# A change to a kernel

A Trainium2 kernel in raw Bass. Each change is traced through the code before it is run; then its result is given, and at the end why.

## The inputs

From the reference program:

~~~python
D_MODEL = 2048
BATCH = 1
SEQ = 512
DEPTH = 1
CHUNK = 64
EPS = 1e-6
SSM_WIDTH = D_MODEL // 4
SSM_GROUP = 16
SSM_GROUPS = SSM_WIDTH // SSM_GROUP
SSM_STATE = 64
MLSTM_WIDTH = D_MODEL - SSM_WIDTH
MLSTM_HEADS = 4
MLSTM_HEAD_DIM = MLSTM_WIDTH // MLSTM_HEADS
CONV_WIDTH = 4
PEER_HEADS = 8
PEER_QUERY_DIM = 256
PEER_NKEYS = 128
PEER_TOPK = 16
PEER_EXPERTS = PEER_NKEYS * PEER_NKEYS
PEER_TOKEN_BLOCK = 128
IN_SPLITS = (SSM_WIDTH, MLSTM_WIDTH, MLSTM_WIDTH, MLSTM_HEADS, MLSTM_HEADS, D_MODEL, D_MODEL)
IN_WIDTH = sum(IN_SPLITS)
IN_OFFSETS = tuple(int(o) for o in np.cumsum(IN_SPLITS)[:-1])
kernel_name = 'hybrid_s5_mlstm_peer_block'
~~~

The reference program's inputs, by name, type and shape:

~~~text
x: float32 [1, 512, 2048]
norm1_g: float32 [1, 2048]
w_in: float32 [1, 2048, 7688]
lam_re: float32 [1, 32, 64]
lam_im: float32 [1, 32, 64]
log_dt: float32 [1, 32]
b_re: float32 [1, 32, 64, 16]
b_im: float32 [1, 32, 64, 16]
c_re: float32 [1, 32, 16, 64]
c_im: float32 [1, 32, 16, 64]
d_skip: float32 [1, 512]
w_glu: float32 [1, 512, 4096]
conv_w: float32 [1, 4, 1536]
conv_b: float32 [1, 1536]
w_q: float32 [1, 4, 384, 384]
w_k: float32 [1, 4, 384, 384]
w_v: float32 [1, 4, 384, 384]
b_i: float32 [1, 4]
b_f: float32 [1, 4]
mh_gain: float32 [1, 1536]
mlstm_skip: float32 [1, 1536]
w_mlstm_out: float32 [1, 1536, 2048]
w_out: float32 [1, 2048, 2048]
norm2_g: float32 [1, 2048]
w_query: float32 [1, 2048, 2048]
key1: float32 [1, 8, 128, 128]
key2: float32 [1, 8, 128, 128]
expert_u: float32 [1, 16384, 2048]
expert_v: float32 [1, 16384, 2048]
norm_f_g: float32 [2048]
~~~

## The kernel

This version passes the check below. Parts that the changes do not touch are left out, as marked.

~~~python
from contextlib import ExitStack
import numpy as np
import concourse.bass as bass
from concourse import mybir
ALU = mybir.AluOpType
ACT = mybir.ActivationFunctionType
AX_X = mybir.AxisListType.X
F32 = mybir.dt.float32
F32R = mybir.dt.float32r
I32 = mybir.dt.int32
U32 = mybir.dt.uint32
P = 128
T = 512
D = 2048
KC = D // P
SSM_W, ML_W, HEADS, HD = 512, 1536, 4, 384
SC, MC, HC = SSM_W // P, ML_W // P, HD // P
TB = T // P
STATE, GROUP, GROUPS = 64, 16, 32
PH, NKEY, TOPK = 8, 128, 16
EPS = 1e-6
UNIT = 2048
U_SSM, U_XM, U_Z, U_GA, U_GB = 0, 4, 16, 28, 44
U_GLU, U_QKV, U_YB, U_WO = 60, 68, 76, 92
U_HEAD = 108
U_FILL = U_HEAD + 6 * PH
U_HOT = U_FILL + 4
GROUPS_E = 32
TD = T - P
BLOCKS = TD // 32
N_UP = 4 * GROUPS_E
N_FILL, N_HOT = 4 * PH, 4 * PH + 4
N_PLAIN = N_HOT + 4 * BLOCKS
U_PLAIN = U_HOT + 4 * BLOCKS
U_DOWN = U_FILL + N_UP - N_FILL
EARLY = GROUPS_E
U_PAIR = U_DOWN + 4 * (EARLY - 1)
N_STREAM = U_PAIR + 8 * (GROUPS_E - EARLY) + 4
GROUPS_D = GROUPS_E // 2
SLOTS = PH * TOPK
FIN_V = 11
TE = TD - P
G1 = 9
G2 = GROUPS_D - G1
J1 = 8 * G1
FIRST_COPIES = N_PLAIN // 4
BATCH1 = 32
def _counts(total, *parts):
    starts, at = [], 0
    for size, times in parts:
        for _ in range(times):
            starts.append((at, min(size, total - at)))
            at += starts[-1][1]
    assert at == total, at
    return starts
SLOTS1 = _counts(SLOTS, (3, N_UP - N_PLAIN - 8 + 4), (2, 4))
# ... lines 57 to 63 stand in the diff
    return 16 * sum(size for _, size in ALL_BATCHES[b % 2:b + 1:2])
def _batch_of(batches, s):
    return next(b for b, (s0, size) in enumerate(batches) if s0 <= s < s0 + size)
O_GLU, O_QKV, O_YB, O_WO, O_UP = 60, 92, 132, 148, 164
V_G1, V_G2, V_GF, V_DSKIP, V_CW, V_CB, V_GAIN, V_SKIP = 0, 16, 32, 48, 52, 100, 112, 124
V_LRE, V_LIM, V_LDT, V_BI, V_BF, N_VEC = 136, 152, 168, 184, 185, 186
LOG2E, LN2_HI, LN2_LO = 1.4426950408889634, 0.693359375, -2.12194440e-4
ROUND = 12582912.0
HALF_PI = (1.5703125, 4.837512969970703125e-4, 7.54978995489188216e-8)
NEG_BIG = -3.0e38
S5_STEPS, ML_STEPS, PK_STEPS, PICK_STEPS = 99, 14, 73, 70
def build(nc, a, out_d):
    ctx = ExitStack()
    with ctx:
        base = (nc.sbuf_base + 63) // 64 * 64
        room = nc.sbuf_usable_end - base
        def S(name, shape, dt, kb):
            size = 4 * int(np.prod(shape[1:]))
            assert kb * 1024 + size <= room, (name, kb * 1024 + size, room)
            return nc.alloc_sbuf_tensor_at(name, shape, dt, offset=base + int(kb * 1024))
        def sem(name):
            return ctx.enter_context(nc.semaphore(name))
        raw = S("raw", [P, 2, UNIT], F32, 0)
        whi = S("whi", [P, 2, UNIT], F32R, 16)
        wlo = S("wlo", [P, 2, UNIT], F32R, 32)
        vec = S("vec", [P, N_VEC], F32, 202)
        ones = S("ones", [P, P], F32, 202.75)
        ones_r = S("ones_r", [P, P], F32R, 203.25)
        ident = S("ident", [P, P], F32, 203.75)
        tri = S("tri", [P, P], F32, 204.25)
        iota = S("iota", [P, P], F32, 204.75)
        rs = S("rs", [P, T], F32, 205.25)
        sq = S("sq", [P, 2, T], F32, 176)
        ms = S("ms", [P, T], F32, 180)
        nt = S("nt", [P, T], F32, 182)
        xt = S("xt", [P, 2, T], F32, 184)
        sqf = S("sqf", [P, 2, T], F32, 192)
        sq_sum = S("sq_sum", [P, T], F32, 200)
        hn_hi = S("hn_hi", [P, KC, T], F32R, 48)
        hn_lo = S("hn_lo", [P, KC, T], F32R, 80)
        x = S("x", [P, KC, T], F32, 112)
        uT = S("uT", [P, SC, T], F32, 144)
        stage = S("stage", [P, 2, T], F32, 152)
        cp = S("cp", [P, 2, 16, 32], F32, 156)
        craw = S("craw", [P, 2, 16, 32], F32, 160)
        wif = S("wif", [P, KC, 64], F32, 164)
        ust = S("ust", [P, SC, 2, T], F32R, 184)
        sk = S("sk", [P, 4, T], F32R, 144)
        b_raw = S("b_raw", [P, 4, 2, P], F32, 164)
        bk = S("bk", [P, 4, 2, P], F32R, 164)
        b_hi = S("b_hi", [P, 4, 2, P], F32R, 140)
        cc = S("cc", [P, 2, 4, 32], F32, 169)
        pc = S("pc", [P, 2, 9, 4], F32, 170)
        rc = S("rc", [P, 8], F32, 170.5)
        cw = S("cw", [P, 40, 16], F32, 171)
        stab = S("stab", [P, 2, 16, 32], F32, 160)
        ptab = S("ptab", [P, 2, 9, 16], F32, 174)
        gt = S("gt", [P, 4, T], F32, 184)
        gout = S("gout", [P, 3, T], F32, 192)
        tab = S("tab", [P, 2, 2, T], F32, 112)
        bus = S("bus", [P, 2, T], F32, 120)
        rin = S("rin", [P, 2, T], F32, 124)
        wst = S("wst", [P, 2, T], F32, 128)
        rout = S("rout", [P, 2, T], F32, 132)
        dtmp = S("dtmp", [P, 2, T], F32, 136)
        ptmp = S("ptmp", [P, 2, T], F32, 140)
        uc = S("uc", [P, T], F32, 198)
        xcs = S("xcs", [P, 2, 2, T], F32R, 120)
        xms = S("xms", [P, 2, 2, T], F32R, 132)
        cv = S("cv", [P, 2, T], F32, 128)
        y_hi = S("y_hi", [P, SC, T], F32R, 176)
        y_lo = S("y_lo", [P, SC, T], F32R, 184)
        sgt = S("sgt", [P, 2, T], F32, 112)
        vt = S("vt", [P, 2, T], F32, 116)
        sa = S("sa", [P, 2, T], F32, 132)
        xc_hi = S("xc_hi", [P, MC, T], F32R, 48)
        xc_lo = S("xc_lo", [P, MC, T], F32R, 72)
        q_hi = S("q_hi", [P, HC, T], F32R, 96)
        q_lo = S("q_lo", [P, HC, T], F32R, 102)
        k_hi = S("k_hi", [P, HC, T], F32R, 108)
# ... lines 144 to 206 left out
        idx_f = S("idx_f", [P, 4, SLOTS], F32, 88)
        tok = S("tok", [P, 1], F32, 90)
        idx_v = S("idx_v", [P, 4, SLOTS], U32, 92)
        idx_e = S("idx_e", [P, SLOTS], U32, 94)
        gate3 = S("gate3", [P, SLOTS], F32, 94.5)
        el = S("el", [P, SLOTS], F32, 95)
        ac = S("ac", [P, SLOTS], F32, 95.5)
# ... lines 214 to 219 left out
        idx_v1 = S("idx_v1", [P, SLOTS], U32, 90.5)
        idx_e1 = S("idx_e1", [P, SLOTS], U32, 91)
        gate1 = S("gate1", [P, SLOTS], F32, 91.5)
        el1 = S("el1", [P, SLOTS], F32, 88)
        ac1 = S("ac1", [P, SLOTS], F32, 88.5)
# ... lines 225 to 314 left out
        def _(sp):
# ... lines 316 to 346 left out
            for g in range(GROUPS_D - 1):
                for v in range(8):
# ... lines 349 to 354 left out
                    if v % 2 == 1 and g + 2 < GROUPS_D:
                        sp.wait_ge(gated_done, 8 * g + 8 + v)
                        nb = (BLOCKS if g + 2 >= G1 else TE // 32) // 4
# ... lines 358 to 361 left out
                    nt_ = TD if g + 1 >= G1 else TE
# ... lines 363 to 376 left out
        def _(pool):
# ... lines 378 to 535 left out
                pool.tensor_tensor(wlo[:, nk, :], raw[:, nk, :], whi[:, nk, :].bitcast(F32), ALU.subtract)\
                    .then_inc(lo_done, 1)
            pool.wait_ge(proj_free, O_UP)
            pool.dma_start(h2_d, h2[:]).then_inc(h2_copied, 16)
            pool.wait_ge(khi_done, 1)
            pool.wait_ge(lo_done, U_HEAD + 4)
            pool.tensor_tensor(key_lo, key_raw[:], key_hi.bitcast(F32), ALU.subtract).then_inc(klo_done, 1)
            def indices(hd):
                for r in range(2):
                    pool.wait_ge(eq_done, 2 * hd + r + 1)
                    for tb in range(TB):
                        e = eqs[r][:, tb * TOPK:(tb + 1) * TOPK, :]
                        last = pool.tensor_tensor(
                            e, e, i12[:, r, tb, :].unsqueeze(1).to_broadcast([P, TOPK, TOPK]), ALU.mult)
                    last.then_inc(eqm_done, 1)
            def head_lo(hd, units):
                for n in units:
                    next_lo(U_HEAD // 2 + 3 * hd + n // 2, n % 2)
            head_lo(0, range(3, 6))
            with pool.Fori(1, PH) as hd:
                head_lo(hd, (0, 1))
                indices(hd - 1)
                head_lo(hd, (2, 3, 4, 5))
            next_lo(U_FILL // 2, 0)
            indices(PH - 1)
            for jj in (1, 2, 3):
                next_lo((U_FILL + jj) // 2, jj % 2)
            ups_flat = up_d.rearrange("n p (t o) -> (n p t) o", o=1)
            ups1_flat = up1_d[0:J1].rearrange("n p (t o) -> (n p t) o", o=1)
            gg_src = g_d.rearrange("n i (g j) t -> g i n (j t)", j=8)
            def activation1(s):
                if s >= SLOTS:
                    return
                b = _batch_of(BATCHES1, s)
                if b >= 2 and s == BATCHES1[b][0]:
                    pool.wait_ge(ac_done, b - 1)
                pool.indirect_dma_start(el1[:, s:s + 1], None, ups1_flat,
                                        bass.IndirectOffsetOnAxis(ap=idx_e1[:, s:s + 1], axis=0))\
                    .then_inc(el_in[b % 2], 16)
            def rows1(s):
                if s >= 4:
                    pool.wait_ge(acc_done, s - 3)
                pool.indirect_dma_start(gv1[s % 4][:], None, ev_d,
                                        bass.IndirectOffsetOnAxis(ap=idx_v1[:, s:s + 1], axis=0),
                                        bounds_check=J1 * P - 1, oob_is_err=False).then_inc(gv_in[s % 4], 16)
            pool.wait_ge(small_done, 2)
            for k in range(2):
                pool.wait_ge(up_out[k], _up_count(J1 // 2))
            for s in range(2 * BATCH1):
                activation1(s)
            pool.wait_ge(hot_used, 8 + 16 * BLOCKS)
            for b in range(2):
                pool.wait_ge(gst_out[b], 16 * (BLOCKS // 2))
            pool.wait_ge(ev_out, 16 * N_UP)
            for s in range(4):
                rows1(s)
            pool.dma_start(gg[:, 0, 0:TE // 32, :], gg_src[0][:, 0:TE // 32, :]).then_inc(g_in, 16)
            for s in range(4, SLOTS):
                rows1(s)
                activation1(s - 4 + 2 * BATCH1)
            pool.wait_ge(acc_done, SLOTS)
            def load_residual(q):
                pool.dma_start(h2[:, 4 * q:4 * q + 4, :], h2_d[:, 4 * q:4 * q + 4, :]).then_inc(h2_copied, 16)
            pool.wait_ge(proj_done, O_UP + N_UP)
            def activation(s):
                if s >= SLOTS:
                    return
                b = _batch_of(SLOTS2, s)
                if s == SLOTS2[b][0]:
                    pool.wait_ge(ac_done, NB1 + b - 1)
                pool.indirect_dma_start(el[:, s:s + 1], None, ups_flat,
                                        bass.IndirectOffsetOnAxis(ap=idx_e[:, s:s + 1], axis=0))\
                    .then_inc(el_in[(NB1 + b) % 2], 16)
            def rows(s):
                if s >= 3:
                    pool.wait_ge(acc_done, SLOTS + s - 2)
                pool.indirect_dma_start(gv[s % 3][:], None, ev_d,
                                        bass.IndirectOffsetOnAxis(ap=idx_v[:, 0, s:s + 1], axis=0))\
                    .then_inc(gv_in[s % 3], 16)
            for s in range(3):
# ... lines 616 to 622 stand in the diff
                rows(s)
                activation(s - 3 + lead)
                if s >= 12 and s % 8 == 4 and s < 44:
                    load_residual((s - 12) // 8)
            pool.wait_ge(gated_done, N_UP)
            pool.memset(sq_sum[:], 0.0).then_inc(qsum_done, 1)
            for d in range(KC - 4):
                add_square(1, d, sqf, d % 2)
            pool.wait_ge(small_done, 3)
            for d in range(FIN_V, KC):
                pool.wait_ge(hg_done, d - FIN_V + 1)
                pool.tensor_tensor(fin[:, d, :], hg[:, d - FIN_V, :], rs[:], ALU.mult).then_inc(finp_done, 1)
        @block.scalar
        def _(act):
            def met():
                act.wait_ge(const_done, 4)
            def split_hi(m, k, free=None):
                act.wait_ge(raw_in[k], 16 * m + 16)
                if free is not None:
                    act.wait_ge(*free)
                act.activation(whi[:, k, :], raw[:, k, :], ACT.Copy).then_inc(hi_done, 1)
            def next_hi(m, k, free):
                nm, nk = (m, 1) if k == 0 else (m + 1, 0)
                split_hi(nm, nk, free)
            def root(r):
                act.wait_ge(ms_done, r + 1)
                act.activation(rs[:], ms[:], ACT.Abs_reciprocal_sqrt).then_inc(rt_done, 1)
            act.wait_ge(const_done, 4)
            act.activation(ones_r[:], ones[:], ACT.Copy).then_inc(const_done, 1)
            g1 = vec[:, V_G1:V_G1 + KC]
            act.wait_ge(vec_in, 16)
            for d in range(KC):
                p = d // 2
                if d % 4 == 0:
                    act.wait_ge(x_in[d // 4], 16)
                act.activation(hn_hi[:, d, :], x[:, d, :], ACT.Copy, scale=g1[:, d:d + 1]).then_inc(ahi_done, 1)
                if p >= 2 and d % 2 == 0:
                    act.wait_ge(ssq_done, 2 * p - 2)
                act.activation((sq, sqf)[p % 2][:, d % 2, :], x[:, d, :], ACT.Square).then_inc(sq_done, 1)
                if d == 3:
                    split_hi(0, 0)
            split_hi(0, 1)
            root(0)
            split_hi(1, 0, (proj_done, 1))
            split_hi(1, 1, (proj_done, 2))
            split_hi(2, 0, (proj_done, 3))
            for d in range(KC):
                act.wait_ge(xn_done, d + 1)
                if d < KC - 1:
                    act.wait_ge(u3_done, d + 1)
                else:
                    act.wait_ge(proj_done, SC)
                act.activation(hn_hi[:, d, :], x[:, d, :], ACT.Copy).then_inc(ahi_done, 1)
            act.wait_ge(proj_free, SC)
            def spilled(m, k, func):
                next_hi(m, k, (proj_done, 2 * m + k))
                act.wait_ge(proj_done, 2 * m + k + 1)
                act.wait_ge(stage_out[k], 16 * (m - U_Z // 2))
                act.activation(stage[:, k, :], mm[k][:], func).then_inc(proj_free, 1)
                act.wait_ge(proj_free, 2 * m + k + 1)
                act.dma_start(spill[2 * m + k - U_Z], stage[:, k, :]).then_inc(stage_out[k], 16)
            def conv_high(n, k):
                act.wait_ge(cv_done, n + 1)
                act.activation(cv[:, k, :], cv[:, k, :], ACT.Silu).then_inc(silu_done, 1)
                met()
                act.wait_ge(silu_done, n + 1)
                act.wait_ge(xc_out[k], 16 * (n // 2))
                act.activation(xcs[:, k, 0, :], cv[:, k, :], ACT.Copy).then_inc(xchi_done, 1)
            def mlstm_tile(m, k, first=False):
                n = 2 * (m - U_XM // 2) + k
                next_hi(m, k, (proj_done, 2 * m + k))
                if not first:
                    conv_high(n - 1, 1 - k)
                act.wait_ge(proj_done, 2 * m + k + 1)
                act.wait_ge(xm_out[k], 16 * (m - U_XM // 2))
                act.activation(stage[:, k, :], mm[k][:], ACT.Copy).then_inc(xmhi_done, 1)
                act.activation(xms[:, k, 0, :], mm[k][:], ACT.Copy).then_inc(proj_free, 1)
            mlstm_tile(U_XM // 2, 0, first=True)
            mlstm_tile(U_XM // 2, 1)
            with act.Fori(U_XM // 2 + 1, U_Z // 2) as m:
# ... lines 703 to 768 left out
            def head(h):
# ... lines 770 to 774 left out
                def weights(s):
                    act.wait_ge(en_done, 4 * h + s + 1)
                    act.activation(ex[:, s % 2, 0:T - P * s], ex[:, s % 2, 0:T - P * s], ACT.Exp).then_inc(ex_done, 1)
# ... lines 778 to 782 left out
                weights(0)
                qkv(5)
                weights(1)
# ... lines 786 to 790 left out
                weights(2)
# ... lines 792 to 795 left out
                weights(3)
# ... lines 797 to 897 left out
            def ups(hd, first=False):
                m = U_HEAD // 2 + 3 * hd
                for jj in range(4):
                    if jj or not first:
# ... lines 902 to 909 left out
            ups(0, first=True)
# ... lines 911 to 955 left out
            def down_hi(g, v):
                if g < G1 or (g == G1 and v == 0):
                    if 8 * g + v:
                        act.wait_ge(half_done, 8 * g + v)
                elif v % 2 == 1:
                    act.wait_ge(half_done, 8 * G1 + 4 * (g - G1) + v // 2 + 1)
                else:
                    act.wait_ge(v_done, 16 * (g - G1) + 2 * v)
                split_hi((U_DOWN + v + 1) // 2 + 4 * g, (v + 1) % 2)
            act.wait_ge(proj_done, O_UP + N_UP)
            for g in range(GROUPS_D - 1):
                for v in range(8):
                    down_hi(g, v)
                    met()
                    act_high(g % 2, v, 8 * g + 8 + v, g + 1 >= G1)
# ... lines 971 to 994 left out
        def _(dve):
# ... lines 996 to 1136 left out
            for i in range(1, 9):
                c0, s0 = ptab[:, 0, i - 1, :], ptab[:, 1, i - 1, :]
                tt(e1, c0, c0, ALU.mult)
                tt(e2, s0, s0, ALU.mult)
                tt(ptab[:, 0, i, :], e1, e2, ALU.subtract)
                stt(ptab[:, 1, i, :], c0, 2.0, s0, ALU.mult, ALU.mult)
# ... lines 1143 to 1594 left out
            step(dve.scalar_tensor_tensor(idx_e[:], idx_f[:, 0, :], float(T), tok[:].to_broadcast([P, SLOTS]),
# ... lines 1596 to 1625 left out
                    dve.tensor_tensor(part, part, bank_parts[b][:, :, 1, :].rearrange("p t j -> p j t"), ALU.add)\
                        .then_inc(gps_free, 1)
            dve.sem_inc(gps_free, 4)
            dve.wait_ge(glo_done, 1)
            dve.wait_ge(lo_done, U_HOT + 1)
            hot_rows(0, 0)
            gate_1, i_1, j_1 = (slot[:, v, TB - 2, :, :].rearrange("p h k -> p (h k)") for v in range(3))
            step(dve.tensor_scalar(tok1[:], tok[:], -float(TD), None, ALU.add))
            step(dve.tensor_scalar(idx_f[:, 3, :], j_1, float(J1 - 1), None, ALU.min))
            step(dve.scalar_tensor_tensor(idx_f[:, 0, :], idx_f[:, 3, :], float(NKEY), i_1, ALU.mult, ALU.add))
            step(dve.scalar_tensor_tensor(idx_e1[:], idx_f[:, 0, :], float(P), tok1[:].to_broadcast([P, SLOTS]),
                                          ALU.mult, ALU.add))
            row_index(idx_v1[:], i_1, j_1)
            step(dve.tensor_tensor(idx_f[:, 0, :], j_1, idx_f[:, 3, :], ALU.is_equal))
            dve.tensor_tensor(gate1[:], idx_f[:, 0, :], gate_1, ALU.mult).then_inc(small_done, 1)
            with dve.Fori(0, BLOCKS // 2 - 1) as r:
                for i in range(8):
                    m = U_HOT // 2 + 4 * r + i // 2
                    next_lo(m, i % 2)
                    hot_rows(8 * r + i + 1, (i + 1) % 2)
                    gather(8 * r + i, i // 4, i % 4)
            for i in range(8):
                r = BLOCKS // 2 - 1
                next_lo(U_HOT // 2 + 4 * r + i // 2, i % 2)
                if i < 7:
                    hot_rows(8 * r + i + 1, (i + 1) % 2)
                gather(8 * r + i, i // 4, i % 4)
            def gate(par, v, n, wide):
                nb = BLOCKS if wide else TE // 32
                g3 = gl[:, v % 2, 0:32 * nb].rearrange("p (n t) -> p n t", n=nb)
                dve.tensor_tensor(g3, g3, gg[:, par, 0:nb, :].rearrange("p n (j t) -> p n j t", j=8)[:, :, v, :],
                                  ALU.mult).then_inc(gated_done, 1)
            def act_low(par, v, n, wide):
                dst, width = (actb, TD) if wide else (acts, TE)
                dve.wait_ge(acthi_done, n + 1)
                dve.tensor_tensor(dst[:, par, 1, v, :], gl[:, v % 2, 0:width], dst[:, par, 0, v, :].bitcast(F32),
                                  ALU.subtract).then_inc(actlo_done, 1)
            def down_lo(g, v):
                split_lo((U_DOWN + v + 1) // 2 + 4 * g, (v + 1) % 2)
            def add_down(g, q):
                for b in range(4):
                    dve.wait_ge(v_done, 16 * (g - G1) + 4 * q + b + 1)
                    dve.tensor_tensor(h2[:, 4 * q + b, 0:TD], h2[:, 4 * q + b, 0:TD], vo2[q % 2][b][:, 0:TD],
                                      ALU.add).then_inc(v_free, 1)
            def add_first(q):
                dve.wait_ge(half_done, 8 * (G1 - 1) + 2 * q + 2)
                for b in range(4):
                    ins = dve.tensor_tensor(h2[:, 4 * q + b, 0:TE], h2[:, 4 * q + b, 0:TE], halves1[4 * q + b], ALU.add)
                    if b % 2 == 1:
                        ins.then_inc(v_free, 1)
            def weigh(s, early):
                buf, sum_, col_, base, nbuf = (gv1, acc1, ac1, 0, 4) if early else (gv, acc, ac, SLOTS, 3)
                dve.wait_ge(gv_in[s % nbuf], 16 * ((0 if early else SLOTS // 4) + s // nbuf + 1))
                if s == 0:
                    dve.tensor_scalar(sum_[:], buf[0][:], col_[:, 0:1], None, ALU.mult).then_inc(acc_done, 1)
                else:
                    dve.wait_ge(acc_done, base + s)
                    dve.scalar_tensor_tensor(sum_[:], buf[s % nbuf][:], col_[:, s:s + 1], sum_[:], ALU.mult, ALU.add)\
                        .then_inc(acc_done, 1)
            def weights1(b):
                s0, size = BATCHES1[b]
                dve.wait_ge(el_in[b % 2], _el_count(b))
                dve.tensor_tensor(ac1[:, s0:s0 + size], el1[:, s0:s0 + size], gate1[:, s0:s0 + size], ALU.mult)\
                    .then_inc(ac_done, 1)
                dve.wait_ge(ac_done, b + 1)
            def weights(b):
                s0, size = SLOTS2[b]
                dve.wait_ge(el_in[(NB1 + b) % 2], _el_count(NB1 + b))
                dve.tensor_tensor(ac[:, s0:s0 + size], el[:, s0:s0 + size], gate3[:, s0:s0 + size], ALU.mult)\
                    .then_inc(ac_done, 1)
                dve.wait_ge(ac_done, len(BATCHES1) + b + 1)
            def early_slots(i):
                for s in range(SLOTS1[i][0], SLOTS1[i][0] + SLOTS1[i][1]):
                    for b, (s0, _) in enumerate(BATCHES1):
                        if s == s0:
                            weights1(b)
                    weigh(s, True)
            def add_gathered(n, t0):
                for b in range(4):
                    dve.wait_ge(acct_done, 4 * n + b + 1)
# ... lines 1706 to 1712 stand in the diff
                        dve.wait_ge(gn_in, 16 + 64 * g)
                    dve.wait_ge(up_in[v % 2], 64 + 64 * g + 16 * (v // 2) + 16)
                    gate((g + 1) % 2, v, 8 * g + 8 + v, g + 1 >= G1)
                    act_low(g % 2, v, 8 * g + 8 + v, g + 1 >= G1)
                    if g == G1 and v == 3:
                        add_gathered(0, TE)
                        dve.wait_ge(acct_free, 4)
                    if v % 2 == 1 and g == G1 - 1:
                        if v == 1:
                            dve.wait_ge(h2_copied, 80)
# ... lines 1723 to 1732 stand in the diff
            for i in range(N_UP - N_PLAIN - 8):
                next_lo(U_PLAIN // 2 + i // 2, i % 2)
                early_slots(i)
            dve.wait_ge(g_in, 16)
            for v in range(8):
                next_lo(U_DOWN // 2 - 4 + v // 2, v % 2)
                dve.wait_ge(up_in[v % 2], 16 * (v // 2) + 16)
                gate(0, v, v, False)
                early_slots(N_UP - N_PLAIN - 8 + v)
                act_low(1, v, v, False)
            for g in range(GROUPS_D - 1):
                down_group(g)
            last, size = SLOTS2[-1]
            for v in range(8):
                if v < 7:
                    down_lo(GROUPS_D - 1, v)
                if v == 0:
                    weights(len(SLOTS2) - 1)
                if v < 2:
                    for s in range(last + size * v // 2, last + size * (v + 1) // 2):
                        weigh(s, False)
                if v == 3:
                    add_gathered(1, TD)
                if v % 2 == 1:
                    add_down(GROUPS_D - 1, v // 2)
            dve.wait_ge(v_free, 8 + 16 * G2)
            norm_scale(2, pv[0])
            dve.sem_inc(small_done, 1)
            step(dve.tensor_scalar(pv[1][:], rs[:], 1.0, None, ALU.mult))
            for d in range(FIN_V):
                dve.scalar_tensor_tensor(fin[:, d, :], h2[:, d, :], vec[:, V_GF + d:V_GF + d + 1], pv[1][:],
                                         ALU.mult, ALU.mult).then_inc(fin_done, 1)
        @block.tensor
        def _(pe):
            def mm3(out, lh, ll, rh, rl, start, stop):
                pe.matmul(out, lh, rh, start=start, stop=False)
                pe.matmul(out, lh, rl, start=False, stop=False)
                return pe.matmul(out, ll, rh, start=False, stop=stop)
            def w(k, c0, width=P):
                return whi[:, k, c0:c0 + width], wlo[:, k, c0:c0 + width]
            def proj(m, k, o, rh, rl, kc=KC, b=None, c0=0, wait=True):
                if wait:
                    pe.wait_ge(lo_done, 2 * m + k + 1)
                pe.wait_ge(proj_free, o - 1)
                out = mm[k if b is None else b][:]
                for d in range(kc):
                    last = mm3(out, *w(k, c0 + P * d), rh[:, d, :], rl[:, d, :], d == 0, d == kc - 1)
                last.then_inc(proj_done, 1)
            def sum_squares(r):
                pe.wait_ge(qsum_done, (KC + 1) * r)
                pe.matmul(st[:], ones[:], sq_sum[:], start=True, stop=True).then_inc(ssq_done, 1)
            pe.wait_ge(const_done, 4)
            for g in range(4):
                for p in (2 * g, 2 * g + 1):
                    pe.wait_ge(sqa_done, p + 1)
                    pe.matmul(st[:], ones[:], (sq, sqf)[p % 2][:, 0, :], start=(p == 0), stop=(p == KC // 2 - 1))\
                        .then_inc(ssq_done, 2)
                pe.wait_ge(lo_done, 1)
                for d in range(4 * g, 4 * g + 4):
                    pe.wait_ge(alo_done[d % 2], d // 2 + 1)
                    last = mm3(mm[0][:], *w(0, P * d), hn_hi[:, d, :], hn_lo[:, d, :], d == 0, d == KC - 1)
            last.then_inc(proj_done, 1)
            for nu in (1, 2):
                proj(nu // 2, nu % 2, nu, hn_hi, hn_lo)
            pe.wait_ge(lo_done, SC)
            pe.wait_ge(proj_free, SC - 2)
            for d in range(KC):
                last = mm3(mm[1][:], *w(1, P * d), hn_hi[:, d, :], hn_lo[:, d, :], d == 0, d == KC - 1)
                if d < KC - 1:
                    last.then_inc(u3_done, 1)
            last.then_inc(proj_done, 1)
            pe.wait_ge(xn_done, KC)
            pe.wait_ge(wif_in, 16)
            for d in range(KC):
                last = pe.matmul(pv[0][0:64, :], wif[:, d, :], x[:, d, :], start=(d == 0), stop=(d == KC - 1))
            last.then_inc(if_done, 1)
            for k in range(2):
                pe.wait_ge(alo_done[k], KC)
            with pe.Fori(U_XM // 2, U_GA // 2) as m:
                for k in range(2):
# ... lines 1813 to 1872 left out
            def head(h, first):
                ma = U_QKV // 2 + h
                o = O_QKV + 10 * h
                def qk(j):
                    if j < 2:
                        pe.wait_ge(proj_free, o - 2 if first else o + j - 1)
# ... lines 1879 to 1921 left out
                if not first:
# ... lines 1923 to 1931 left out
                if not first:
# ... lines 1933 to 1993 left out
            def query(hd, k, first=False):
                pe.wait_ge(lo_done, U_HEAD + 6 * hd + k + 1)
                if not first:
                    pe.wait_ge(qlo_done, 2 * hd)
                for d in range(KC):
                    if first and k == 0:
# ... lines 2000 to 2003 left out
                    if first and k == 1 and d < KC - 1:
# ... lines 2005 to 2020 left out
            query(0, 0, first=True)
            query(0, 1, first=True)
# ... lines 2023 to 2071 left out
            def down(g, v):
# ... lines 2073 to 2076 left out
                for b in range(4):
                    if h == 0:
                        pe.wait_ge(v_free, 16 * (g - G1) + 4 * q + b + 1)
# ... lines 2080 to 2088 left out
            def first_down(g, v, first=False, final=False):
# ... lines 2090 to 2093 left out
                for b in range(4):
                    if first and h == 0 and b % 2 == 0:
# ... lines 2096 to 2102 left out
            for v in range(8):
                if v == 4:
                    pe.wait_ge(proj_free, O_UP + N_UP)
                first_down(0, v, first=True)
            with pe.Fori(1, G1 - 1) as g:
                for v in range(8):
                    first_down(g, v)
            for v in range(8):
                first_down(G1 - 1, v, final=True)
            def gathered(n, sums):
                pe.wait_ge(acc_done, SLOTS * (n + 1))
# ... lines 2114 to 2119 left out
            for v in range(8):
# ... lines 2121 to 2124 left out
                down(G1, v)
            with pe.Fori(G1 + 1, GROUPS_D - 1) as g:
# ... lines 2127 to 2223 left out
~~~

## The check

Each version is built for the chip and then run in the instruction-level simulator with its race detector on. The run must end, and the outputs must be finite and agree with the reference within bounds. A version can fail by a data race, a semaphore race, a deadlock, NaN or inf, wrong values, a read of memory that it has not written, or a refusal by the build. The simulator fills memory that was never written with NaN and refuses most reads of bytes that still belong to an earlier tile.

## Change 1, to the kernel above

~~~diff
--- before.py
+++ after.py
@@ -57,7 +57,7 @@
 BATCHES1 = _counts(SLOTS, (BATCH1, SLOTS // BATCH1))
 def _up_count(pairs):
     return 16 * pairs + 16 * min(pairs, N_PLAIN // 2)
-SLOTS2 = _counts(SLOTS, (7, G1 - 1), (11, 4), (12, 2), (4, 1))
+SLOTS2 = _counts(SLOTS, (5, 1), (6, 4), (7, 4), (11, 5), (12, 1), (4, 1))
 NB1 = len(BATCHES1)
 ALL_BATCHES = BATCHES1 + SLOTS2
 def _el_count(b):
@@ -616,7 +616,7 @@
                 rows(s)
             for k in range(2):
                 pool.wait_ge(up_out[k], _up_count(N_UP // 2))
-            lead = SLOTS2[1][0] + SLOTS2[1][1]
+            lead = 2 * SLOTS2[1][1]
             for s in range(lead):
                 activation(s)
             for s in range(3, SLOTS):
@@ -1706,7 +1706,8 @@
                     dve.tensor_tensor(h2[:, 4 * b:4 * b + 4, t0:t0 + P], h2[:, 4 * b:4 * b + 4, t0:t0 + P],
                                       vo2[0][b][:].rearrange("p (d t) -> p d t", t=P), ALU.add).then_inc(acct_free, 1)
             def down_group(g):
-                s0, size = SLOTS2[g - 1] if g else (0, 0)
+                s0, size = SLOTS2[g]
+                first = 3 if g == 0 else 0
                 for v in range(8):
                     down_lo(g, v)
                     if v == 0:
@@ -1723,10 +1724,12 @@
                         add_first(v // 2)
                     if v % 2 == 1 and g >= G1:
                         add_down(g, v // 2)
-                    if v == 0 and size:
-                        weights(g - 1)
-                    for s in range(s0 + size * v // 8, s0 + size * (v + 1) // 8):
-                        weigh(s, False)
+                    if v == first:
+                        weights(g)
+                    if v >= first:
+                        k, n_ = v - first, 8 - first
+                        for s in range(s0 + size * k // n_, s0 + size * (k + 1) // n_):
+                            weigh(s, False)
             dve.tensor_scalar(zero_r[:], ident[:], 0.0, None, ALU.mult)
             for b in range(2):
                 dve.wait_ge(gst_out[b], 16 * (BLOCKS // 2))
~~~

### Trace

1. The hunks.
 - `SLOTS2` becomes sizes 5, 6×4, 7×4, 11×5, 12, 4 (it was 7×8, 11×4, 12×2, 4). This touches `el_in`, `ac_done`, `el`, `ac` and `_el_count`.
 - `lead` goes from `SLOTS2[1][0] + SLOTS2[1][1]` to `2 * SLOTS2[1][1]`. It sets the Pool order of `activation` and `rows`.
 - `down_group(g)` takes `SLOTS2[g]` instead of `SLOTS2[g - 1]`, with `first = 3` in group 0.
 - `weights(g)` runs at `v == first`, and the `weigh` calls spread over v from `first` to 7. This touches `ac`, `acc`, `gv`, `gv_in` and `acc_done`.

2. Batch totals. 5 + 24 + 28 + 55 + 12 + 4 = 128, so the assert in `_counts` holds. There are 1+4+4+5+1+1 = 16 batches. Their starts are 0, 5, 11, 17, 23, 29, 36, 43, 50, 57, 68, 79, 90, 101, 112, 124. Groups 0 to 14 (`GROUPS_D - 1` = 15) use batches 0 to 14. The tail uses `SLOTS2[-1]`, batch 15, with `weights(len(SLOTS2) - 1)`, size 4. Each batch is used exactly once.

3. Slot coverage. In group 0, n_ = 5 and size = 5, so v = 3..7 take slots 0, 1, 2, 3, 4. In group 1, size 6 over 8 steps covers 5..10. In group 14, size 12 covers 112..123. The tail gives `124 + 4*v//2`: 124, 125 at v = 0 and 126, 127 at v = 1. `weights(g)` precedes the first `weigh` of its group and ends with its own wait on `ac_done`, so the `ac` columns are complete before they are read.

4. Lead. `lead` = 2·6 = 12, but the first two batches end at slot 10, so the prologue also issues slot 11, the first of batch 2. Does that hang? `activation(11)` waits `ac_done >= NB1 + 2 - 1` = 5, with NB1 = 4, which means `weights(0)` is complete. `weights(0)` waits `el_in[0]` at 16·(32+32+5) = 1104. Slots 0..4 were issued before slot 11. Pool therefore stalls in its prologue until DVE reaches group 0, v = 3, and then goes on. The `weigh(0)` that follows needs row 0, issued earlier still. No cycle arises here.

5. Steady state, starts. Inside the loop `activation(s + 9)` follows `rows(s)`. The start of batch b waits for `weights(b-2)` after `rows(s0_b - 9)`. `weights(b-2)` needs the weighs below s0_{b-2}, hence rows below it. Two successive batches total at least 11, so those rows have been issued. For b = 3: `activation(17)` at s = 8 waits for `weights(1)`, which needs weighs 0..4 and so rows up to 4. This closes.

6. Steady state, ends. Can DVE wait at `weights(b)` for a slot that Pool holds behind a `rows` wait? The last slot e of batch b is issued after `rows(e - 9)`, which waits `acc_done >= SLOTS + e - 11`, i.e. weigh e-12 done. At `weights(b)`, weighs up to s0_b - 1 are done, so size ≤ 12 is required. The largest is batch 14: slot 123 is issued at s = 114, `rows(114)` waits SLOTS + 112, meaning weigh 111 is done, the last slot of batch 13 and of group 13. It fits with nothing to spare. With 11: batch 9, slot 67 at s = 58, needs weigh 55, below 57. Batch 15: slot 127 at s = 118 needs weigh 115, in group 14. Its start at 124, s = 115, needs `weights(13)` and weigh 112; both precede the tail.

7. Semaphore sharing on `el_in`. Batches of equal parity share one semaphore. Batch b is issued only after `ac_done` shows `weights(b-2)` finished, so increments of the later batch cannot meet the earlier wait. Batch 0 waits `ac_done` 3 and batch 1 waits 4, which are early batches 2 and 3 of the same parity. The Trainium skill's warning about two DMAs in flight on one semaphore is met: the wait is always on the full total of everything issued on it.

8. `gv` and `acc_done`. `weigh` waits `gv_in[s % 3]` at 16·(32 + s//3 + 1), and `rows(s)` reuses a buffer only after weigh s-3. The increments stay in slot order on DVE. No change of indices occurs.

9. The first write of `acc` moves from group 1 to group 0, v = 3. Could its bytes still belong to someone? Its address stands in left-out lines. The order reaching it: `gv_in[0]` comes from a DMA that Pool issued after `pool.wait_ge(proj_done, O_UP + N_UP)`, and `el_in` from one issued after `up_out[k]` at the full count. So all up projections and their spills precede the write. The buffers of the group loop (`acts`, `gl`, `gg`) stay live in later groups, when `acc` was already live before the change, so they cannot share its bytes.

10. Does the earlier stall depend on later DVE work? DVE at group 0, v = 3 needs the last up tiles out. The last pre-group `next_lo` splits unit U_DOWN, since `down_lo(0, v)` starts at U_DOWN + 1, so every up unit is split before group 0. ACT waits `proj_done` at O_UP + N_UP before its group loop. The spill code itself is left out, but no printed wait ties it to DVE past v = 3.

11. Residual loads. They are issued at s = 12, 20, 28, 36, after weighs 10, 18, 26, 34: groups 1, 3, 4, 5 (formerly 2, 3, 4, 5). DVE waits `h2_copied` 80 at group 8, v = 1, with slots below 50 weighed; row 36 needs only weigh 33 or 34. No hang. The first load moves slightly earlier. The printed user of such row space, `gv1`, is finished by `pool.wait_ge(acc_done, SLOTS)`; the place of `h2` itself stands in left-out lines.

12. Tail. PE `gathered(1)` needs `acc_done` 256, reached at tail v = 1, before `add_gathered(1, TD)` at v = 3. The operands of the moved instructions are the same tiles in the same forms.

13. Weighing. The riskiest points are the size-12 batch with lead 12, closed by `rows(114)` needing only weigh 111, and the earlier `acc` write, ordered by the `gv_in` and `el_in` waits. No printed line gives a failure, so the forecast is that the version passes, with residual doubt on unseen aliases.

Verdict before the run: it passes the check (chance of passing: 84 in 100).

### Result

The version passed the check. It also gave the right result on a Trainium2 chip.

## Why change 1 passed

A near version deadlocked:

~~~text
DeadlockException: Deadlock detected!
simulate(): machine quiescent with 7 timeline(s) still parked — deadlock:
  Core 0: DVE waits for PL, PL waits for DVE.
  The program has branches, so an instruction said to be still to come may never run.
  Core 0: DVE is stuck at I-11400 (TensorTensor, kernel.py:1694): el_in0 (Sem229) is 2048 and must be >= 2064. PL I-3455 (DMACopy, kernel.py:606) would add 16, but comes 3 instructions after I-3451, where PL is stuck.
[cut]
~~~

From that version to this one:

~~~diff
--- before.py
+++ after.py
@@ -617,5 +617,5 @@
             for k in range(2):
                 pool.wait_ge(up_out[k], _up_count(N_UP // 2))
-            lead = SLOTS2[1][0] + SLOTS2[1][1]
+            lead = 2 * SLOTS2[1][1]
             for s in range(lead):
                 activation(s)
~~~

The tight place is `weights(14)`, whose batch holds 12 slots, 112 to 123. It waits `el_in[0]` at 16·(64 + 65) = 2064, where 65 = 5+6+6+7+7+11+11+12. With `lead = 2 * SLOTS2[1][1]` = 12, Pool issues `activation(123)` after `rows(114)`. That row waits `acc_done >= SLOTS + 112`, so weighs 0 to 111 suffice, and all of them precede `weights(14)` on DVE.

The near version's `SLOTS2[1][0] + SLOTS2[1][1]` gives 5 + 6 = 11. Then `activation(123)` follows `rows(115)`, which waits `SLOTS + 113`: weigh 112, the first slot behind `weights(14)` itself. The message fits this: DVE parks with `el_in0` at 2048 against 2064, one DMA of 16 short, and the missing `DMACopy` lies 3 instructions beyond the place where Pool is stuck. It names neither slot nor batch, but 2064 is the even-parity total only at batch 14.

The rule comes from the code: under this row wait a batch may hold no more slots than `lead`. The 11-slot batches satisfied the near version; the 12-slot one did not. The larger lead makes Pool stall at slot 11 until `weights(0)`, which needs only slots 0 to 4, already issued.

The trace in hindsight. Step 6 decided it: it derived the limit of 12 and found that `rows(114)` needs only weigh 111, "with nothing to spare"; the near version's run, one slot shorter, bears that out. Step 4 closed the new stall in the prologue correctly.

Step 11 is false in "after weighs 10, 18, 26, 34": by `acc_done >= SLOTS + s - 2` the rows at s = 12, 20, 28, 36 need weighs 9, 17, 25, 33, so its "33 or 34" is 33. The groups it lists stay right.

Steps 9, 10 and 11 rested partly on left-out lines (the place of `acc`, the spills, aliases of `h2`). The simulator pass settles these for its checks; the separate chip run gave the right result.

To carry over. When batch sizes or the prefetch lead change in such a two-queue loop, find the row wait that stands before each batch's last prefetch and check that it needs no work behind that batch's own wait; here that means no batch larger than `lead`.
